# A change to a kernel

A Trainium2 kernel in raw Bass. Each change is traced through the code before it is run; then its result is given, and at the end why.

## The inputs

From the reference program:

~~~python
D_MODEL = 1024
BATCH = 1
SEQ = 1024
DEPTH = 1
MLA_HEADS = 8
MLA_NOPE = 64
MLA_ROPE = 32
MLA_V = 64
MLA_Q_RANK = 256
MLA_KV_RANK = 128
ROPE_THETA = 10000.0
DIFF_HEADS = 4
DIFF_HEAD_DIM = 64
DIFF_V = 2 * DIFF_HEAD_DIM
T5_BUCKETS = 32
T5_MAX_DIST = 128
N_EXPERTS = 32
TOP_K = 4
D_EXPERT = 1024
SWIGLU_LIMIT = 7.0
SWIGLU_ALPHA = 1.702
Q_BLOCK = 128
EXPERT_BLOCK = 128
NORM_EPS = 1e-5
NEG_INF = -1e30
OFF_KV = MLA_Q_RANK
OFF_DQ = OFF_KV + MLA_KV_RANK + MLA_ROPE
OFF_DK = OFF_DQ + DIFF_HEADS * 2 * DIFF_HEAD_DIM
OFF_DV = OFF_DK + DIFF_HEADS * 2 * DIFF_HEAD_DIM
OFF_GATE = OFF_DV + DIFF_HEADS * DIFF_V
IN_TOTAL = OFF_GATE + 2 * D_MODEL
IN_SPLITS = (OFF_KV, OFF_DQ, OFF_DK, OFF_DV, OFF_GATE)
kernel_name = "hybrid_mla_diffattn_t5_moe"
_drawn_inputs = setup_inputs
def setup_inputs(seed: int = 0) -> dict:
    key = jax.random.key(seed)
    ks = jax.random.split(key, 24)
    f32 = jnp.float32
    def nrm(k, shape, scale):
        return jax.random.normal(k, shape, f32) * scale
    mla_q_out = MLA_HEADS * (MLA_NOPE + MLA_ROPE)
    mla_kv_out = MLA_HEADS * (MLA_NOPE + MLA_V)
    x = jax.random.normal(ks[0], (BATCH, SEQ, D_MODEL), f32)
    offset = jax.random.randint(ks[1], (BATCH, 1), 0, 4096, dtype=jnp.int32)
    positions = (offset + jnp.arange(SEQ, dtype=jnp.int32)[None, :]).astype(jnp.int32)
    return {
        "x": x,
        "positions": positions,
        "norm_mix": 1.0 + nrm(ks[2], (DEPTH, D_MODEL), 0.02),
        "w_in": nrm(ks[3], (DEPTH, D_MODEL, IN_TOTAL), D_MODEL ** -0.5),
        "mla_q_norm": 1.0 + nrm(ks[4], (DEPTH, MLA_Q_RANK), 0.02),
        "w_q_b": nrm(ks[5], (DEPTH, MLA_Q_RANK, mla_q_out), MLA_Q_RANK ** -0.5),
        "mla_kv_norm": 1.0 + nrm(ks[6], (DEPTH, MLA_KV_RANK), 0.02),
        "w_kv_b": nrm(ks[7], (DEPTH, MLA_KV_RANK, mla_kv_out), MLA_KV_RANK ** -0.5),
        "diff_lambda": nrm(ks[8], (DEPTH, 4, DIFF_HEAD_DIM), 0.1),
        "diff_subln": 1.0 + nrm(ks[9], (DEPTH, DIFF_V), 0.02),
        "rel_bias": nrm(ks[10], (T5_BUCKETS, DIFF_HEADS), 0.5),
        "w_up_mla": nrm(ks[11], (DEPTH, MLA_HEADS * MLA_V, D_MODEL), (MLA_HEADS * MLA_V) ** -0.5),
        "w_up_diff": nrm(ks[12], (DEPTH, DIFF_HEADS * DIFF_V, D_MODEL), (DIFF_HEADS * DIFF_V) ** -0.5),
        "w_out": nrm(ks[13], (DEPTH, D_MODEL, D_MODEL), D_MODEL ** -0.5),
        "norm_ffn": 1.0 + nrm(ks[14], (DEPTH, D_MODEL), 0.02),
        "w_router": nrm(ks[15], (DEPTH, D_MODEL, N_EXPERTS), D_MODEL ** -0.5),
        "b_router": nrm(ks[16], (DEPTH, N_EXPERTS), 0.01),
        "w1": nrm(ks[17], (DEPTH, N_EXPERTS, D_MODEL, 2 * D_EXPERT), D_MODEL ** -0.5),
        "b1": nrm(ks[18], (DEPTH, N_EXPERTS, 2 * D_EXPERT), 0.02),
        "w2": nrm(ks[19], (DEPTH, N_EXPERTS, D_EXPERT, D_MODEL), D_EXPERT ** -0.5),
        "b2": nrm(ks[20], (DEPTH, N_EXPERTS, D_MODEL), 0.02),
        "norm_final": 1.0 + nrm(ks[21], (D_MODEL,), 0.02),
    }
def setup_inputs(seed=0):
    import zlib
    import numpy as np
    out = dict(_drawn_inputs(seed))
    spreads = {}
    factors = {'mla_q_norm': 4.626,
     'mla_kv_norm': 4.683,
     'b1': 16.43,
     'b2': 18.856,
     'norm_final': 20.755,
     'diff_subln': 16.491,
     'b_router': 3.928,
     'norm_ffn': 4.101}
    for name, (base, spread) in spreads.items():
        noise = np.random.default_rng([zlib.crc32(name.encode()), seed]).standard_normal(out[name].shape)
        drawn = base * np.exp(spread * noise) if base else spread * noise
        out[name] = __import__('jax').numpy.asarray(drawn.astype(out[name].dtype))
    for name, factor in factors.items():
        out[name] = (out[name] * factor).astype(out[name].dtype)
    return out
~~~

## The kernel

This version passes the check below. Parts that the changes do not touch are left out, as marked.

~~~python
from contextlib import ExitStack
import numpy as np
import concourse.bass as bass
from concourse import mybir
F32 = mybir.dt.float32
I32 = mybir.dt.int32
U32 = mybir.dt.uint32
ALU = mybir.AluOpType
ACT = mybir.ActivationFunctionType
AX = mybir.AxisListType.X
P = 128
SEQ = 1024
D = 1024
KT = D // P
TT = SEQ // P
HALF = 512
EPS = 1e-5
NEG = -1e30
MLA_HEADS, NOPE, ROPE, MLA_V = 8, 64, 32, 64
# ... lines 20 to 36 left out
JH = JOB // P
# ... lines 38 to 76 left out
def rope_rows():
    half = np.arange(0, ROPE, 2, dtype=np.float32) / np.float32(ROPE)
    f = np.tile(np.power(np.float32(10000.0), -half), 2 * P // ROPE)
# ... lines 80 to 95 left out
class Since:
    def __init__(self, sem, count):
        self.sem, self.count = sem, count
class Chain:
    def __init__(self, eng, sem, base=0):
        self.eng, self.sem, self.n = eng, sem, base
# ... lines 102 to 117 left out
    g.sem = lambda name: ctx.enter_context(nc.semaphore(name))
# ... lines 119 to 122 left out
    g.before = g.sb("before", [P, P])
# ... lines 124 to 159 left out
def bank(g, b, n=1):
    return g.banks[:, b * HALF:(b + n) * HALF]
DV_EARLY = 3
def stage_front(g, io):
# ... lines 164 to 174 left out
    projected, lat_out, lat_sq, lat_sum, lat_root, lat_done = (
        g.sem(n) for n in ("projected", "lat_out", "lat_sq", "lat_sum", "lat_root", "lat_done"))
    row_made, row_out, row_moved, row_flipped, bias_made, bias_masked = (
        g.sem(n) for n in ("row_made", "row_out", "row_moved", "row_flipped", "bias_made", "bias_masked"))
    g.row_made, g.row_out = row_made, row_out
    g.lat_sq, g.lat_out = lat_sq, lat_out
    value_made, value_out, angles, trig, steps = (
        g.sem(n) for n in ("value_made", "value_out", "angles", "trig", "latent_steps"))
# ... lines 183 to 200 left out
    with nc.Block() as block:
        @block.sync
        def _(sp):
# ... lines 204 to 207 left out
            half = ROPE // 2
            for to, col, n in ((0, OFF_KR, ROPE), (ROPE, OFF_KR + half, half), (ROPE + half, OFF_KR, half)):
# ... lines 210 to 332 left out
        def _(dve):
# ... lines 334 to 364 left out
            def argument(quarter, out):
                chain.step(nc.vector.tensor_scalar(turns_i, angle, 1.0 / turn, quarter, ALU.mult, ALU.add))
                chain.step(nc.vector.tensor_copy(turns, turns_i))
                src = angle
                for part in (part1, part2, part3):
                    chain.step(nc.vector.scalar_tensor_tensor(out=out, in0=turns, scalar=-float(part), in1=src, op0=ALU.mult, op1=ALU.add))
                    src = out
                chain.step(nc.vector.tensor_scalar(out, out, quarter * turn, limit, ALU.add, ALU.min))
# ... lines 373 to 375 left out
            for m in range(3):
# ... lines 377 to 381 left out
                if m == 1:
                    argument(0.25, arg_cos)
                    dve.sem_inc(angles, 1)
# ... lines 385 to 398 left out
            chain.step(nc.vector.tensor_tensor(kr, kr, rot, ALU.add))
# ... lines 400 to 435 left out
def move_pair_biases(g, io, pool):
# ... lines 437 to 441 left out
    with pool.Fori(0, TT) as i:
        for n in range(1 + DIFF_HEADS):
            pool.wait_ge(g.general_steps, GENERAL_STEPS * i + (3 + 2 + n * (1 + 2 * (BUCKETS - 1))))
            pool.sem_inc(g.carried, 1)
            pool.dma_start(io.pair_bias[n, bass.ds(i * P, P), :], v.acc if n else v.mask).then_inc(g.general_dma, 16)
            pool.wait_ge(g.general_dma, GENERAL_OUT * i + (GENERAL_IN + 16 * (n + 1)))
            pool.sem_inc(g.carried, 1)
def make_pair_biases(g, dve):
# ... lines 450 to 456 left out
    with dve.Fori(0, TT) as i:
# ... lines 458 to 461 left out
        for h in range(DIFF_HEADS):
            chain.step(nc.vector.tensor_scalar(v.acc, v.mask, v.rel[:, h:h + 1], None, ALU.add))
            for b, least in enumerate(thresholds()):
                col = b * DIFF_HEADS + h
                chain.step(nc.vector.tensor_scalar(v.tmp, v.dist, float(least), v.delta[:, col:col + 1], ALU.is_ge, ALU.mult))
                chain.step(nc.vector.tensor_tensor(v.acc, v.acc, v.tmp, ALU.add))
            dve.wait_ge(g.general_dma, GENERAL_OUT * i + (GENERAL_IN + 16 * (h + 2)))
PAIR_DMAS = 9
def load_pair(g, io, sp, hp):
# ... lines 471 to 473 left out
    half = ROPE // 2
    for k in range(2):
        for to, step, col, n in ((0, NOPE, 0, NOPE), (2 * NOPE, ROPE, NOPE, ROPE),
                                 (2 * NOPE + 2 * ROPE, ROPE, NOPE + half, half),
                                 (2 * NOPE + 2 * ROPE + half, ROPE, NOPE, half)):
# ... lines 479 to 486 left out
def side_plan():
    units = [(kind, 0, half) for kind, half in PAIR_UNITS]
    fill, done, ready, tile = [[] for u in range(MLA_STEPS)], [[] for u in range(MLA_STEPS)], [len(units)], DV_EARLY
    for p in range(MLA_HEADS // 2):
        base, spread = 2 * TT * p, ((0, 3), (1, 3), (2, 2)),
        for first in (0, 3) if p == MLA_HEADS // 2 - 1 else (0,):
            k = 0
            for r, count in spread:
                fill[base + first + r] = [(len(units), k + n) for n in range(count)]
                k += count
# ... lines 497 to 499 left out
        if p + 1 < MLA_HEADS // 2:
            for r, (kind, half) in enumerate(PAIR_UNITS):
                fill[base + TT + r] = [(len(units), n) for n in range(1 if kind == KEYS else 2)]
                done[base + TT + r].append(len(units))
                units.append((kind, p + 1, half))
            ready.append(len(units))
    return units, fill, done, ready
def stage_mla(g, io):
# ... lines 508 to 510 left out
        g.sem(n) for n in ("side_made", "side_taken", "q_rotated", "rot_steps"))
# ... lines 512 to 528 left out
    rotated = lambda n: sum(kind == ROTATE for kind, p, half in units[:n])
    unit_bank = lambda n: bank(g, (2, 3, 0, 1, 4, 5)[n] if n < len(PAIR_UNITS) else 7)
    with nc.Block() as block:
# ... lines 532 to 539 left out
        def _(pool):
            def bring_masks(general):
# ... lines 542 to 545 left out
                with pool.Fori(0, MLA_HEADS // 2) as hp:
                    for u in range(UNITS):
                        pool.wait_ge(scored, UNITS * hp + (u + 1))
                        pool.sem_inc(g.carried, 1)
                        pool.dma_start(mask[:, u % 2, :], io.pair_bias[0, (u % TT) * P:(u % TT + 1) * P, :]).then_inc(g.general_dma, 16)
                        pool.wait_ge(g.general_dma, MLA_MASKS_IN + 16 * (UNITS * hp + (u + 1)))
                        pool.sem_inc(g.carried, 1)
            either(g, pool, bring_masks)
        @block.tensor
        def _(pe):
            def attend(general):
# ... lines 557 to 560 left out
                def side(n, k):
                    kind, p, half = units[n]
                    if k == 0:
                        if n >= len(PAIR_UNITS):
                            wait_taken(n)
                        if kind == ROTATE and half == 0:
                            pe.wait_ge(w_pair, 16 * PAIR_DMAS * (p + 1))
                    cols = slice(half * HALF, (half + 1) * HALF)
# ... lines 569 to 615 left out
                for n, (kind, p, half) in enumerate(units[:len(PAIR_UNITS)]):
# ... lines 617 to 632 left out
        def _(dve):
# ... lines 634 to 638 left out
            def attend(general):
# ... lines 640 to 642 left out
                def side(n):
                    kind, p, half = units[n]
                    if kind != ROTATE:
                        return
                    cols = slice(half * HALF, (half + 1) * HALF)
# ... lines 648 to 651 left out
                    for j in range(2):
                        nc.vector.tensor_tensor(q_t[p % 2][j][NOPE:HEAD_QK, cols], rot[j * ROPE:(j + 1) * ROPE, 0, cols],
                                                rot[j * ROPE:(j + 1) * ROPE, 1, cols], ALU.add).then_inc(q_rotated, 1)
                def row_max(u):
# ... lines 656 to 658 left out
                    if general:
                        dve.wait_ge(g.general_dma, MLA_MASKS_IN + 16 * (u + 1))
                        nc.vector.tensor_tensor(s, s, mask[:, u % 2, :], ALU.add).then_inc(masked, 1)
                    else:
                        nc.vector.tensor_tensor(s[:, i * P:(i + 1) * P], s[:, i * P:(i + 1) * P], g.causal[:, :], ALU.add).then_inc(masked, 1)
# ... lines 664 to 694 left out
        def _(act):
            def attend(general):
                end, late_before = key_range(general)
                def side(n):
                    kind, p, half = units[n]
# ... lines 700 to 702 left out
                    if kind == VALUES:
                        nc.scalar.activation(at(g, V_DIFF + p * HALF, HALF), unit_bank(n), ACT.Copy).then_inc(side_taken, 1)
                        return
                    cols = slice(half * HALF, (half + 1) * HALF)
                    for j in range(2):
                        src = unit_bank(n)[j * NOPE:(j + 1) * NOPE]
                        if kind == PLAIN:
                            last = nc.scalar.activation(q_t[p % 2][j][0:NOPE, cols], src, ACT.Copy)
                        else:
                            last = nc.scalar.activation(k_t[p % 2][j][0:NOPE, cols], src, ACT.Copy, scale=MLA_SCALE)
# ... lines 713 to 718 left out
                def copy_early(u):
                    keys = min(HALF, (end(u % TT) + 1) * P)
                    act.wait_ge(turned0, u + 1)
                    nc.scalar.activation(prob_t[:, u % 2, 0:keys], bank(g, 4)[:, 0:keys], ACT.Copy).then_inc(pt_act, 1)
# ... lines 723 to 776 left out
def stage_diff(g, io):
# ... lines 778 to 788 left out
    first, second = slice(0, DIFF_DIM), slice(DIFF_DIM, P)
# ... lines 790 to 794 left out
    with nc.Block() as block:
# ... lines 796 to 802 left out
        def _(pool):
            def bring_biases(general):
# ... lines 805 to 807 left out
                with pool.Fori(0, DIFF_HEADS) as h:
                    for i in range(TT):
                        pool.wait_ge(scored, HALVES * h + (2 * i + 1))
                        pool.sem_inc(g.carried, 1)
                        pool.dma_start(pair_bias[:, i % 2, :].unsqueeze(1), io.pair_bias.rearrange("h (i p) k -> p h i k", p=P)[:, bass.ds(h + 1, 1), i, :]).then_inc(g.general_dma, 16)
                        pool.wait_ge(g.general_dma, DIFF_BIASES_IN + 16 * (TT * h + (i + 1)))
                        pool.sem_inc(g.carried, 1)
            either(g, pool, bring_biases)
        @block.tensor
        def _(pe):
            def attend(general):
# ... lines 819 to 830 left out
                def score(u, c):
# ... lines 832 to 836 left out
                    cols = slice(i * P, (i + 1) * P)
# ... lines 838 to 887 left out
        def _(dve):
# ... lines 889 to 895 left out
            nc.vector.tensor_scalar(g.lam[:, 5:6], g.lam[:, 4:5], -LAMBDA_INIT, None, ALU.add).then_inc(lam_steps, 1)
            dve.wait_ge(lam_steps, 3)
            nc.vector.tensor_copy(g.lam[:, 6:7], g.lam[:, 5:6]).then_inc(y_out, 2)
            def attend(general):
                end, late_before = key_range(general)
                ahead, fill, done = unit_plan(general)
                def low(n):
                    h, kind, c = unit_of(n, general)
                    cols, src = slice(c * HALF, (c + 1) * HALF), unit_bank(n, general)
# ... lines 905 to 914 left out
                def row_max(u):
                    h, i = divmod(u, TT)
                    keys, near = (end(i) + 1) * P, 0 if general else max(0, i - 1) * P
                    for c in range(2):
# ... lines 919 to 921 left out
                        if general:
                            dve.wait_ge(g.general_dma, DIFF_BIASES_IN + 16 * (u + 1))
                            nc.vector.tensor_tensor(sc, sc, pair_bias[:, i % 2, :], ALU.add).then_inc(biased, 1)
                        else:
                            nc.vector.tensor_tensor(sc[:, near:keys], sc[:, near:keys],
                                                    bias_t[:, h, 2 * P - (keys - near):2 * P], ALU.add).then_inc(biased, 1)
                        dve.wait_ge(biased, s + 1)
                        nc.vector.reduce_max(neg_max[:, s % HALVES:s % HALVES + 1], sc[:, 0:keys], AX, negate=True).then_inc(max_known, 1)
                def combine(u):
# ... lines 931 to 938 left out
                    nc.vector.scalar_tensor_tensor(out=prob[:, s, 0:keys], in0=prob[:, s + 1, 0:keys], scalar=share[:, i:i + 1],
                                                   in1=prob[:, s, 0:keys], op0=ALU.mult, op1=ALU.add).then_inc(combined, 1)
# ... lines 941 to 971 left out
        def _(act):
            nc.scalar.activation(g.lam[:, 2:4], g.lam[:, 0:2], ACT.Exp).then_inc(lam_steps, 1)
            def attend(general):
                end, late_before = key_range(general)
                ahead, fill, done = unit_plan(general)
                def high(n):
                    h, kind, c = unit_of(n, general)
                    cols, src = slice(c * HALF, (c + 1) * HALF), unit_bank(n, general)
                    act.wait_ge(projected, n + 1)
                    if kind == KEY:
                        k0, k1 = k_c[h % 2]
                        for out, rows in ((k0[first, cols], first), (k0[second, cols], first), (k1[second, cols], second), (k1[first, cols], second)):
                            last = nc.scalar.activation(out, src[rows], ACT.Copy)
                    else:
                        for c0, rows in ((0, first), (1, second)):
                            last = nc.scalar.activation(q_c[c0][rows, cols], src[rows], ACT.Copy, scale=DIFF_SCALE)
# ... lines 988 to 1002 left out
                def copy_early(u):
                    keys = min(HALF, (end(u % TT) + 1) * P)
                    act.wait_ge(turned0, u + 1)
                    nc.scalar.activation(prob_t[:, u % 2, 0:keys], bank(g, 4)[:, 0:keys], ACT.Copy).then_inc(pt_act, 1)
# ... lines 1007 to 1027 left out
def stage_merge(g, io):
# ... lines 1029 to 1044 left out
    with nc.Block() as block:
# ... lines 1046 to 1059 left out
        def _(pe):
# ... lines 1061 to 1072 left out
            pe.sem_inc(made, 2)
            with pe.Fori(0, KT // 2) as i:
                for s in range(2):
                    pe.wait_ge(w_tile[s], 64 * i + 64)
                    halves = [slice(h * HALF, (h + 1) * HALF) for h in range(2)]
# ... lines 1078 to 1093 left out
        def _(act):
            act.wait_ge(sub_steps, GAIN)
            nc.scalar.activation(g.ssq[:, :], g.ssq[:, :], ACT.Sqrt, scale=1.0 / DIFF_V, bias=g.eps[:, 0:1]).then_inc(sub_steps, 1)
            for n in range(0, 16, 2):
                act.wait_ge(turned, n + 1)
                if n < 8:
                    last = nc.scalar.activation(yt[:, n // 2, 0:HALF], bank(g, n % 8), ACT.Copy)
                else:
                    last = nc.scalar.activation(yt[:, n // 2, 0:HALF], bank(g, n % 8), ACT.Copy, scale=g.gain_sub[:, 1:2])
                last.then_inc(copied_a, 1)
            for k in range(KT):
                nc.scalar.activation(h_hi[:, k, :], ht[:, k, :], ACT.Copy).then_inc(h_hi_ready, 1)
            def high(s, rounds):
                act.wait_ge(w_tile[s], 64 * rounds + 64)
                nc.scalar.activation(w_parts[:, s, 0], at(g, W_MERGE + 3072 * s, 2 * SEQ).rearrange("p (b k n) -> p b k n", b=2, k=KT),
                                     ACT.Copy).then_inc(w_hi_ready, 1)
# ... lines 1110 to 1123 left out
        def _(dve):
            dve.sem_inc(merged, 2)
# ... lines 1126 to 1130 left out
            for rows in (slice(0, 16), slice(16, 32)):
# ... lines 1132 to 1148 left out
            def merge(i, last):
                for s in range(2):
                    if not (last and s == 1):
                        low(2 * i + s + 1, 1 - s)
                    for h in range(2):
# ... lines 1154 to 1158 left out
                        nc.vector.tensor_tensor(out[:, bass.ds(2 * i + s, 1), h * HALF:(h + 1) * HALF], gate[:, 2 * h, :],
                                                gate[:, 2 * h + 1, :], ALU.add).then_inc(merged, 1)
# ... lines 1161 to 1181 left out
def stage_out(g, io):
# ... lines 1183 to 1219 left out
    before, perm = at(g, ORDER + 256, JOBS)[0:JOBS], at(g, ORDER + 320, JOBS)[0:JOBS]
    rank_of, key_of = at(g, ORDER + 384, 1)[0:JOBS], at(g, ORDER + 400, 1)[0:JOBS]
    code_of = at(g, ORDER + 448, P)[0:JOBS]
    with nc.Block() as block:
# ... lines 1224 to 1285 left out
        def _(pe):
# ... lines 1287 to 1344 left out
            for t in range(TT):
# ... lines 1346 to 1352 left out
                if t == 6:
                    pe.wait_ge(keyed.sem, keyed.count + 1)
                    nc.tensor.transpose(bank(g, 3)[0:JOBS, 0:P], key, g.ident[:, :])
                    nc.tensor.transpose(bank(g, 3)[0:JOBS, P:2 * P], code, g.ident[:, :]).then_inc(counted, 1)
            pe.wait_ge(keyed.sem, keyed.count + 2)
            nc.tensor.matmul(bank(g, 0)[:, 0:JOBS], code_of, perm, start=True, stop=True).then_inc(counted, 1)
        @block.scalar
        def _(act):
# ... lines 1361 to 1376 left out
            nc.scalar.activation(gates_t, bank(g, 2, 2)[0:EXPERTS], ACT.Copy).then_inc(gates_out, 1)
            for t in range(TT):
                act.wait_ge(bias_made, t + 1)
                nc.scalar.activation(x2[:, t, :], bank(g, 4 + 2 * (t % 2), 2), ACT.Copy).then_inc(based, 1)
        @block.vector
        def _(dve):
            chain = g.chain = Chain(dve, chain_s)
            def add(t):
# ... lines 1385 to 1390 left out
                nc.vector.tensor_tensor(x2[:, t, :], bank(g, 2 * s, 2), x[:, s, :], ALU.add).then_inc(added, 1)
# ... lines 1392 to 1399 left out
            def choose(t):
                dve.wait_ge(scored, t + 1)
                nc.vector.tensor_tensor(logits[:, t, :], bank(g, 6)[:, 0:EXPERTS], b_r, ALU.add).then_inc(biased, 1)
# ... lines 1403 to 1407 left out
            def member_of(t):
                ranks = slice(t * TOP_K, (t + 1) * TOP_K)
# ... lines 1410 to 1416 left out
                nc.vector.tensor_tensor(earlier[:, t + 1, :], earlier[:, t, :], member[:, t, :], ALU.add).then_inc(ranked, 1)
                dve.wait_ge(ranked, t + 1)
            def gates_of(t):
                ranks = slice(t * TOP_K, (t + 1) * TOP_K)
# ... lines 1421 to 1427 left out
            def place_of(t):
                ranks = slice(t * TOP_K, (t + 1) * TOP_K)
                dve.wait_ge(placed, t + 1)
                chain.step(nc.vector.tensor_tensor(place[:, t, :], bank(g, 7)[:, t * EXPERTS:(t + 1) * EXPERTS], start_row, ALU.add))
# ... lines 1432 to 1438 left out
            for rows in (slice(EXPERTS, 2 * EXPERTS), slice(2 * EXPERTS, P)):
                chain.step(nc.vector.memset(at(g, B_IN + 2 * D_EXP, D)[rows], 0.0))
            dve.wait_ge(router_in, 32)
            add(0)
            for t in range(TT):
                norm(t)
                if t + 1 < TT:
                    add(t + 1)
# ... lines 1447 to 1463 left out
            for j in range(2, LIST // JOB):
                chain.step(nc.vector.scalar_tensor_tensor(out=more, in0=cnt, scalar=float(JOB * j), in1=more, op0=ALU.is_gt, op1=ALU.add))
            chain.step(nc.vector.tensor_tensor(tri2, v.tri, more.unsqueeze(1).broadcast_to([P, EXPERTS, EXPERTS]), ALU.mult))
            chain.step(nc.vector.reduce_sum(upto, tri2, AX))
            chain.step(nc.vector.tensor_scalar(g.total[:, 0:1], upto[:, EXPERTS - 1:EXPERTS], float(EXPERTS), None, ALU.add))
            chain.step(nc.vector.tensor_copy(job_e, v.job_no))
            chain.step(nc.vector.tensor_copy(job_id[:, 0:EXPERTS], v.expert_row))
            chain.step(nc.vector.tensor_scalar(job_id[:, EXPERTS:JOBS], job_e, float(EXPERTS), None, ALU.add))
# ... lines 1472 to 1477 left out
            chain.step(nc.vector.tensor_scalar(job_d, job_d, 1.0, None, ALU.add))
# ... lines 1479 to 1481 left out
            chain.step(nc.vector.scalar_tensor_tensor(out=job_d, in0=job_e, scalar=float(LIST // JOB), in1=job_d, op0=ALU.mult, op1=ALU.add))
# ... lines 1483 to 1490 left out
            chain.step(nc.vector.scalar_tensor_tensor(out=job_n, in0=job_w, scalar=-float(JOB), in1=job_n, op0=ALU.mult, op1=ALU.add))
# ... lines 1492 to 1496 left out
            chain.step(nc.vector.tensor_scalar(key[:, 0:1], key[:, 0:1], float(64 * 2 * SEQ), None, ALU.add))
            nc.vector.scalar_tensor_tensor(out=code, in0=place_f, scalar=float(CODE), in1=code, op0=ALU.mult, op1=ALU.add).then_inc(keyed.sem, 1)
            dve.wait_ge(keyed.sem, keyed.count + 1)
# ... lines 1500 to 1502 left out
            chain.step(nc.vector.tensor_scalar(b1_t[:, :, FT:], src[:, :, FT:], 1.0, None, ALU.add))
# ... lines 1504 to 1511 left out
            chain.step(nc.vector.tensor_scalar(g.job_place[:, 0:JOBS], code, 1.0 / CODE, -0.5 * MOST / CODE, ALU.mult, ALU.add))
            chain.step(nc.vector.tensor_scalar(g.job_expert[:, 0:JOBS], code, 1.0 / (CODE * LIST // JOB),
                                               -0.5 * (1 - 1.0 * (CODE - MOST) * JOB / (CODE * LIST)), ALU.mult, ALU.add))
            chain.step(nc.vector.tensor_copy(place_f, g.job_place[:, 0:JOBS]))
            chain.step(nc.vector.scalar_tensor_tensor(out=g.job_count[:, 0:JOBS], in0=place_f, scalar=-float(CODE), in1=code, op0=ALU.mult, op1=ALU.add))
# ... lines 1517 to 1547 left out
def stage_experts(g, io):
# ... lines 1549 to 1554 left out
    y_made, yg_dve, yg_act = (g.sem("moe_" + n) for n in ("y_made", "yg_dve", "yg_act"))
    act_hi_ready, act_lo_ready, w_hi_ready, w_lo_ready, piece_used = (
        g.sem("moe_" + n) for n in ("act_hi_ready", "act_lo_ready", "w_hi_ready", "w_lo_ready", "piece_used"))
    low_out, joined = Since(g.lat_sq, 6), Since(g.lat_out, 3)
    w1, w2 = weight_slots(g)
    xg, yg = tiled(g, XG, JH, D), tiled(g, YG, JH, D)
    xt, act_t = tiled(g, XT, KT, JOB), tiled(g, ACT_T, FT, JOB)
    glu, sig, lin = (tiled(g, EG + n * HALF, 2, JOB) for n in range(3))
    low_sums, low_added = at(g, EG, D)[0:P // 2], Since(g.row_made, 3)
# ... lines 1564 to 1577 left out
    weight = lambda n, h: g.entries[:, bass.ds(2 * JH * n + (2 * h + 1), 1)]
# ... lines 1579 to 1581 left out
    with nc.Block() as block:
# ... lines 1583 to 1612 left out
        def _(pool):
# ... lines 1614 to 1616 left out
            def find_rows(n, seen):
                nc.gpsimd.tensor_copy(rows_in, ent.bitcast(I32)[:, bass.ds(n, 1), :, 0]).then_inc(rows_known, 1)
                pool.wait_ge(rows_known, seen)
                pool.sem_inc(g.carried, 1)
            def scatter(halves):
                for h in range(JH):
                    rows = P if h < halves else FEW
                    pool.indirect_dma_start(out=io.acc, out_offset=bass.IndirectOffsetOnAxis(ap=rows_out[0:rows, h:h + 1], axis=0),
                                            in_=yg[0:rows, h, :], in_offset=None, compute_op=ALU.add,
                                            bounds_check=ROWS - 1, oob_is_err=True).then_inc(scattered, 16)
            def by_halves(n, step):
                count = pool.value_load(g.job_count[0:1, bass.ds(n, 1)], min_val=0, max_val=SEQ)
                with pool.If(count > P):
                    step(2)
                with pool.Else():
                    step(1)
            pool.sem_inc(yg_free, 1)
            load_entries(1)
            pool.wait_ge(g.acc_out, 16 * TT)
            for t in range(TT):
                pool.indirect_dma_start(out=io.acc, out_offset=bass.IndirectOffsetOnAxis(ap=g.row_ids[:, t:t + 1], axis=0),
                                        in_=x2[:, t, :], in_offset=None, compute_op=ALU.add,
                                        bounds_check=ROWS - 1, oob_is_err=True).then_inc(scattered, 16)
            pool.wait_ge(scattered, 16 * TT)
            total = pool.value_load(g.total[0:1, 0:1], min_val=EXPERTS, max_val=JOBS)
            with pool.Fori(0, JOBS) as n:
                with pool.If(total > n):
                    pool.wait_ge(ent_in, 16 * n + 32)
                    pool.wait_ge(x_turned, 4 * n + 4)
# ... lines 1646 to 1652 stand in the diff
                    pool.sem_inc(g.carried, 1)
                    by_halves(n, scatter)
                    pool.wait_ge(scattered, 32 * n + (16 * TT + 32))
                    pool.sem_inc(yg_free, 1)
                with pool.Else():
                    pool.nop()
            pool.wait_ge(ent_in, 16 * total + 32)
        @block.tensor
        def _(pe):
            def turn_x(halves):
                for k in range(KT):
                    for h in range(halves):
                        last = nc.tensor.transpose(bank(g, 4 + k // 2)[:, (k % 2) * JOB + h * P:(k % 2) * JOB + (h + 1) * P],
# ... lines 1666 to 1671 stand in the diff
                        last = nc.tensor.matmul(bank(g, 2 * (c % 2) + s)[:, a * JOB:a * JOB + P], w1[c][:, s, k, a * P:(a + 1) * P],
                                                xt[:, k, 0:P], start=(k == 0), stop=(k == KT - 1))
                last.then_inc(made, 1)
            def first_wide(n, c, s, rows):
# ... lines 1676 to 1681 stand in the diff
                        last = nc.tensor.matmul(sums[:, 0, :], first_part[p][:, 1, k, :], x_hi[:, k, :], start=False, stop=(k == KT - 1),
                                                skip_group_check=rows < JOB or k == KT - 1)
                    if a == 0:
                        last.then_inc(slot_used.sem, 1)
                last.then_inc(made, 1)
            def turn_next(n, next_count):
                pe.wait_ge(gathered, 32 * n + 64)
                with pe.If(next_count > P):
                    turn_x(2)
                with pe.Else():
                    turn_x(1)
            def job(n, wide, count, next_count):
                pe.wait_ge(xt_dve, 2 * n + 2)
                pe.wait_ge(xt_act, 4 * n + 4)
                for c in range(4):
                    pe.wait_ge(g.w_in[c], 32 * n + 32)
                    if c >= 2:
                        pe.wait_ge(act_ready, 4 * n + (c - 1))
# ... lines 1700 to 1710 stand in the diff
                            first_wide(n, c, s, MID)
                if not wide:
                    turn_next(n, next_count)
                halves = 2 if wide else 1
                if wide:
                    pe.sem_inc(piece_used, 2)
                pe.wait_ge(act_lo_ready, 4 * n + 3)
                for c in range(2):
                    for q in range(4 * c, 4 * c + 4):
                        pe.wait_ge(w_lo_ready, 8 * n + (q + 1))
                        if q == 3:
                            pe.wait_ge(act_lo_ready, 4 * n + 4)
                            if wide:
                                turn_next(n, next_count)
# ... lines 1725 to 1730 left out
                        for h in range(halves):
# ... lines 1732 to 1734 left out
                            else:
                                with pe.If(count > MID):
# ... lines 1737 to 1747 left out
            with nc.Fori(0, JOBS, engines=[mybir.EngineType.PE], hint_back_edge=True) as n:
                with pe.If(total > n):
                    count = pe.value_load(g.job_count[0:1, bass.ds(n, 1)], min_val=0, max_val=SEQ)
                    next_count = pe.value_load(g.job_count[0:1, bass.ds(n + 1, 1)], min_val=0, max_val=SEQ)
                    with pe.If(count < P + 1):
                        job(n, False, count, next_count)
                    with pe.Else():
                        job(n, True, count, next_count)
                with pe.Else():
                    pe.nop()
        def first_free(eng, n, p):
            if p % 2 == 0:
                eng.wait_ge(slot_used.sem, USES * n + (slot_used.count + p // 2 + 1))
            else:
                eng.wait_ge(made, 8 * n + (p + 1) // 2)
        def second_free(eng, n, q):
            if q % 4 < 3:
                eng.wait_ge(slot_used.sem, USES * n + (slot_used.count + W1_PIECES // 2 + 3 * (q // 4) + q % 4 + 1))
# ... lines 1766 to 1768 left out
        def _(act):
            def take_x(n, wide):
                if wide:
                    for k in range(KT):
                        if k % 2 == 0:
                            act.wait_ge(x_turned, 4 * n + (k // 2 + 1))
                        last = nc.scalar.activation(x_hi[:, k, :], bank(g, 4 + k // 2)[:, (k % 2) * JOB:(k % 2 + 1) * JOB], ACT.Copy,
# ... lines 1776 to 1779 left out
                for k in range(KT // 2, KT):
                    if k % 2 == 0:
                        act.wait_ge(x_turned, 4 * n + k // 2 + 1)
                    nc.scalar.activation(xt[:, k, 0:P], bank(g, 4 + k // 2)[:, (k % 2) * JOB:(k % 2) * JOB + P], ACT.Copy,
                                         scale=g.gain_ffn[:, k:k + 1]).then_inc(xt_act, 1)
            def high(n, q, wide):
# ... lines 1786 to 1791 left out
                if not wide and q >= 6:
                    act.wait_ge(piece_used, 2 * n + (q - 5))
                nc.scalar.activation(second_part(q, wide)[:, 0], piece_of(q), ACT.Copy).then_inc(w_hi_ready, 1)
            def first_high(n, p):
                if p % 4 == 0:
                    act.wait_ge(g.w_in[p // 4], 32 * n + 32)
                if p >= 4:
                    first_free(act, n, p - 4)
                nc.scalar.activation(first_part[p][:, 0], first_of(p), ACT.Copy).then_inc(v_hi_ready.sem, 1)
            def job(n, wide, count, next_count):
                def split(i):
                    if i < W1_PIECES:
                        first_high(n, i)
                    else:
                        high(n, i - W1_PIECES, True)
                w = JOB if wide else P
# ... lines 1808 to 1815 stand in the diff
                for c in range(4):
                    if wide:
                        split(4 * c + 4)
                        take_low(c, 0)
                        split(4 * c + 5)
                    act.wait_ge(g_ready, 8 * n + 2 * c + 2)
                    nc.scalar.activation(sig[:, :, 0:w], glu[:, :, 0:w], ACT.Sigmoid, scale=ALPHA).then_inc(s_ready, 1)
                    if wide:
                        split(4 * c + 6)
                        take_low(c, 1)
                        split(4 * c + 7)
                    act.wait_ge(act_ready, 4 * n + (c + 1))
                    nc.scalar.activation(act_hi[:, 2 * c:2 * c + 2, 0:w], act_t[:, 2 * c:2 * c + 2, 0:w], ACT.Copy).then_inc(act_hi_ready, 1)
                    if not wide and c < 3:
                        high(n, 2 * c, False)
                        high(n, 2 * c + 1, False)
                if wide:
                    for q in range(4, 6):
                        high(n, q, wide)
                    with act.If(next_count > P):
                        take_x(n + 1, True)
                    with act.Else():
                        take_x(n + 1, False)
                else:
                    take_x(n + 1, False)
                for q in range(6, 8):
                    high(n, q, wide)
                def next_high():
                    with act.If(next_count > P):
                        for p in range(3):
                            second_free(act, n, p + 4)
                            first_high(n + 1, p)
                    with act.Else():
                        act.nop()
                def whole(halves):
                    act.wait_ge(yg_free, n + 1)
                    for h in range(halves):
                        act.wait_ge(y_made, 4 * n + (3 + h if wide else 4))
                        nc.scalar.activation(yg[:, h, HALF:], bank(g, 2 + h), ACT.Copy, scale=weight(n, h)).then_inc(yg_act, 1 if wide else 2)
                if not wide:
# ... lines 1856 to 1866 stand in the diff
                    nc.scalar.activation(low_sums[:, HALF:], bank(g, 3)[P // 2:P], ACT.Copy).then_inc(yg_act, 1)
            act.sem_inc(yg_act, 2)
            first_high(0, 0)
            take_x(0, True)
            for p in range(1, 3):
                first_high(0, p)
            total = act.value_load(g.total[0:1, 0:1], min_val=EXPERTS, max_val=JOBS)
            with act.Fori(0, JOBS) as n:
                with act.If(total > n):
                    count = act.value_load(g.job_count[0:1, bass.ds(n, 1)], min_val=0, max_val=SEQ)
                    next_count = act.value_load(g.job_count[0:1, bass.ds(n + 1, 1)], min_val=0, max_val=SEQ)
                    with act.If(count > P):
                        job(n, True, count, next_count)
                    with act.Else():
                        job(n, False, count, next_count)
# ... lines 1882 to 1890 left out
        def _(dve):
# ... lines 1892 to 1908 left out
                nc.vector.tensor_tensor(part[:, 1], piece_of(q), part[:, 0], ALU.subtract).then_inc(w_lo_ready, 1)
            def first_low(n, p):
                dve.wait_ge(v_hi_ready.sem, W1_PIECES * n + (v_hi_ready.count + p + 1))
                nc.vector.tensor_tensor(first_part[p][:, 1], first_of(p), first_part[p][:, 0], ALU.subtract).then_inc(v_lo_ready.sem, 1)
            def job(n, wide, count, next_count, expert):
                def split(i):
                    if i < W1_PIECES:
                        first_low(n, i)
                    else:
                        low(n, i - W1_PIECES, True)
                w = JOB if wide else P
                if wide:
                    first_low(n, 3)
                else:
# ... lines 1923 to 1929 stand in the diff
                    last.then_inc(joined.sem, 1)
                    dve.wait_ge(joined.sem, 8 * n + (joined.count + 2 * c + s + 1))
                    nc.vector.tensor_scalar(dst, dst, limit, None, ALU.min).then_inc(ready, 2)
                def plain(c, s):
                    dst, ready, limit = ((glu, g_ready, LIMIT), (lin, l_ready, LIMIT + 1.0))[s]
                    dve.wait_ge(made, 8 * n + 2 * c + s + 1)
                    for a in range(2):
                        nc.vector.tensor_scalar(dst[:, a, 0:w], bank(g, 2 * (c % 2) + s)[:, a * JOB:a * JOB + w],
                                                b1_t[:, bass.ds(expert, 1), s * FT + 2 * c + a], limit, ALU.add, ALU.min).then_inc(ready, 1)
                for c in range(4):
                    if wide:
                        split(4 * c + 4)
                        join(c, 0)
                        split(4 * c + 5)
# ... lines 1944 to 1958 left out
                    fs = slice(2 * c, 2 * c + 2)
# ... lines 1960 to 1962 left out
                    if wide:
                        with dve.If(count > MID):
                            low_act(act_lo[:, fs, 0:JOB], slice(0, JOB)).then_inc(act_lo_ready, 1)
                        with dve.Else():
                            low_act(act_lo[:, fs, 0:P], slice(0, P))
                            low_act(act_hi[:, fs, MID:JOB], slice(P, MID)).then_inc(act_lo_ready, 1)
                    else:
                        low_act(act_lo[:, fs, 0:P], slice(0, P)).then_inc(act_lo_ready, 1)
# ... lines 1971 to 1977 left out
                        take_x(n + 1, True)
                    with dve.Else():
                        take_x(n + 1, False)
                else:
                    take_x(n + 1, False)
                for q in range(6, 8):
                    low(n, q, wide)
                def next_low():
                    with dve.If(next_count > P):
                        for p in range(3):
                            first_low(n + 1, p)
                    with dve.Else():
                        dve.nop()
                def whole(halves):
# ... lines 1992 to 1998 stand in the diff
                        dve.sem_inc(low_added.sem, 2)
# ... lines 2000 to 2020 stand in the diff
                first_low(0, p)
            total = dve.value_load(g.total[0:1, 0:1], min_val=EXPERTS, max_val=JOBS)
            with dve.Fori(0, JOBS) as n:
                with dve.If(total > n):
                    expert = dve.value_load(g.job_expert[0:1, bass.ds(n, 1)], min_val=0, max_val=EXPERTS - 1)
                    count = dve.value_load(g.job_count[0:1, bass.ds(n, 1)], min_val=0, max_val=SEQ)
                    next_count = dve.value_load(g.job_count[0:1, bass.ds(n + 1, 1)], min_val=0, max_val=SEQ)
                    with dve.If(count > P):
                        job(n, True, count, next_count, expert)
                    with dve.Else():
                        job(n, False, count, next_count, expert)
                with dve.Else():
                    dve.nop()
            dve.wait_ge(end.gain_in, 16)
# ... lines 2035 to 2089 left out
~~~

## The check

Each version is built for the chip and then run in the instruction-level simulator with its race detector on. The run must end, and the outputs must be finite and agree with the reference within bounds. A version can fail by a data race, a semaphore race, a deadlock, NaN or inf, wrong values, a read of memory that it has not written, or a refusal by the build. The simulator fills memory that was never written with NaN and refuses most reads of bytes that still belong to an earlier tile.

## Change 1, to the kernel above

~~~diff
--- before.py
+++ after.py
@@ -1646,7 +1646,7 @@
                     find_rows(n + 1, 2 * n + 2)
                     by_halves(n + 1, lambda halves: gather_rows(g, io, pool, halves))
                     load_entries(n + 2)
-                    pool.wait_ge(yg_dve, 2 * n + 4)
+                    pool.wait_ge(yg_dve, 3 * n + 6)
                     pool.wait_ge(yg_act, 2 * n + 4)
                     nc.gpsimd.tensor_copy(rows_out, ent.bitcast(I32)[:, bass.ds(n, 1), :, 0]).then_inc(rows_known, 1)
                     pool.wait_ge(rows_known, 2 * n + 3)
@@ -1666,6 +1666,13 @@
                                                    xg[:, h, k * P:(k + 1) * P], g.ident[:, :])
                     if k % 2 == 1:
                         last.then_inc(x_turned, 1)
+            def bank_free(n, b):
+                if b < 2:
+                    pe.wait_ge(yg_dve, 3 * n + (b + 1))
+                else:
+                    pe.wait_ge(yg_act, 2 * n + (b - 1))
+                if b == 3:
+                    pe.wait_ge(yg_dve, 3 * n + 3)
             def first_narrow(n, c, s):
                 for a in range(2):
                     for k in range(KT):
@@ -1676,6 +1683,8 @@
                 for a in range(2):
                     p = 4 * c + 2 * s + a
                     pe.wait_ge(v_lo_ready.sem, W1_PIECES * n + (v_lo_ready.count + p + 1))
+                    if c == 0:
+                        bank_free(n, 2 * s + a)
                     sums = wide_sums(c, s, a)
                     for k in range(KT):
                         nc.tensor.matmul(sums[:, :, 0:rows], first_part[p][:, 0, k, :], x_both[:, :, k, 0:rows], start=(k == 0), stop=(k == KT - 1))
@@ -1700,11 +1709,9 @@
                     for s in range(2):
                         if not wide:
                             if c < 2:
-                                pe.wait_ge((yg_dve, yg_act)[c], 2 * n + (s + 1))
+                                bank_free(n, 2 * c + s)
                             first_narrow(n, c, s)
                             continue
-                        if c == 0:
-                            pe.wait_ge((yg_dve, yg_act)[s], 2 * n + 2)
                         with pe.If(count > MID):
                             first_wide(n, c, s, JOB)
                         with pe.Else():
@@ -1808,8 +1815,10 @@
                 if wide:
                     first_high(n, 3)
                 else:
-                    act.sem_inc(low_out.sem, 8)
+                    act.sem_inc(low_out.sem, 9)
                 def take_low(c, s):
+                    if c == 0 and s == 0:
+                        act.wait_ge(yg_dve, 3 * n + 3)
                     act.wait_ge(made, 8 * n + 2 * c + s + 1)
                     b = 4 * (c % 2) + 2 * s
                     nc.scalar.activation((glu, lin)[s], bank(g, b, 2).rearrange("p (a y t) -> p a y t", a=2, y=2)[:, :, 1, :], ACT.Copy).then_inc(low_out.sem, 1)
@@ -1856,11 +1865,12 @@
                     whole(1)
                     return
                 with act.If(count > MID):
+                    act.sem_inc(low_out.sem, 1)
                     next_high()
                     whole(2)
                 with act.Else():
                     act.wait_ge(y_made, 4 * n + 2)
-                    nc.scalar.activation(low_sums[:, 0:HALF], bank(g, 1)[P // 2:P], ACT.Copy)
+                    nc.scalar.activation(low_sums[:, 0:HALF], bank(g, 1)[P // 2:P], ACT.Copy).then_inc(low_out.sem, 1)
                     next_high()
                     whole(1)
                     act.wait_ge(y_made, 4 * n + 4)
@@ -1923,7 +1933,7 @@
                     dve.sem_inc(joined.sem, 8)
                 def join(c, s):
                     dst, ready, limit = ((glu, g_ready, LIMIT), (lin, l_ready, LIMIT + 1.0))[s]
-                    dve.wait_ge(low_out.sem, 8 * n + (low_out.count + 2 * c + s + 1))
+                    dve.wait_ge(low_out.sem, 9 * n + (low_out.count + 2 * c + s + 1))
                     for a in range(2):
                         last = nc.vector.scalar_tensor_tensor(out=dst[:, a, :], in0=wide_sums(c, s, a)[:, 0, :], scalar=b1_t[:, bass.ds(expert, 1), s * FT + 2 * c + a],
                                                               in1=dst[:, a, :], op0=ALU.add, op1=ALU.add)
@@ -1992,7 +2002,7 @@
                     dve.wait_ge(yg_free, n + 1)
                     for h in range(halves):
                         dve.wait_ge(y_made, 4 * n + (1 + h if wide else 2))
-                        nc.vector.tensor_scalar(yg[:, h, 0:HALF], bank(g, h), weight(n, h), None, ALU.mult).then_inc(yg_dve, 1 if wide else 2)
+                        nc.vector.tensor_scalar(yg[:, h, 0:HALF], bank(g, h), weight(n, h), None, ALU.mult).then_inc(yg_dve, h + 1 if wide else 3)
                 if wide:
                     with dve.If(count > MID):
                         whole(2)
@@ -2000,21 +2010,24 @@
                         next_low()
                     with dve.Else():
                         whole(1)
+                        upper = slice(0, P // 2)
+                        def add_low(c):
+                            half = low_sums[:, c * HALF:(c + 1) * HALF]
+                            return nc.vector.tensor_tensor(half, half, bank(g, 1 + 2 * c)[upper], ALU.add)
+                        dve.wait_ge(low_out.sem, 9 * n + (low_out.count + 9))
+                        add_low(0).then_inc(yg_dve, 1)
                         next_low()
                         dve.wait_ge(yg_act, 2 * n + 4)
-                        upper = slice(0, P // 2)
-                        for c in range(2):
-                            last = nc.vector.tensor_tensor(low_sums[:, c * HALF:(c + 1) * HALF], low_sums[:, c * HALF:(c + 1) * HALF],
-                                                           bank(g, 1 + 2 * c)[upper], ALU.add)
-                        last.then_inc(low_added.sem, 1)
+                        add_low(1).then_inc(low_added.sem, 1)
+                        dve.wait_ge(yg_dve, 3 * n + 5)
                         dve.wait_ge(low_added.sem, 2 * n + (low_added.count + 1))
                         nc.vector.tensor_scalar(yg[upper, 1, :], low_sums, weight(n, 1)[upper], None, ALU.mult).then_inc(yg_dve, 1)
-                        dve.wait_ge(yg_dve, 2 * n + 4)
+                        dve.wait_ge(yg_dve, 3 * n + 6)
                         dve.sem_inc(low_added.sem, 1)
                 else:
                     whole(1)
                     dve.sem_inc(low_added.sem, 2)
-            dve.sem_inc(yg_dve, 2)
+            dve.sem_inc(yg_dve, 3)
             first_low(0, 0)
             take_x(0, True)
             for p in range(1, 3):
~~~

### Trace

1. Hunks in order.
   - Pool waits `yg_dve` at `3 * n + 6` instead of `2 * n + 4`.
   - PE gains `bank_free(n, b)` on `yg_dve` and `yg_act`.
   - `first_wide` calls it for c = 0, per accumulator bank.
   - The narrow path calls it for c < 2; the old waits on (yg_dve, yg_act) go.
   - ACT: the narrow job adds 9 to `low_out`, and `take_low(0, 0)` waits `yg_dve`.
   - ACT's tail: `low_out` rises by one in both count branches.
   - DVE: `join` counts nine per job, and `whole` adds `h + 1` or 3.
   - DVE's MID tail: the bank 1 addition moves before `next_low`, with new waits.
   - The initial `yg_dve` is 3.

2. Does `yg_dve` rise by 3 on every path?
   - Above MID, h = 0 adds 1 and h = 1 adds 2.
   - Narrow adds 3.
   - In the middle case, `whole(1)` adds 1, `add_low(0)` adds 1 and the final product adds 1.
   - From 3, job 0 ends at 6, job 1 at 9, and job n at 3n+6. Pool's `3 * n + 6` is therefore the full job. The printed waits on `yg_dve` all use the new scale.

3. Does `bank_free` release a bank too early? Before job n, job n-1 moved the count from 3n to 3n+3.
   - Bank 0 needs 3n+1. The first increment sits on the read of `bank(g, 0)`.
   - Bank 1 needs 3n+2. Above MID, only the h = 1 read (to 3n+3) meets it. In the middle case `add_low(0)`, which reads bank 1, gives exactly 3n+2. Narrow gives 3n+3.
   - Bank 2 needs `yg_act` 2n+1, the h = 0 copy of `bank(g, 2 + h)`; a narrow job gives 2n+2.
   - Bank 3 needs 2n+2 and also `yg_dve` 3n+3. In the middle case the DVE reads bank 3 in `add_low(1)`, and the later product that gives 3n+3 follows a wait on `low_added`. Both readers are done.
   - Job 0: the initial 3 and 2 meet all four.

4. Does `2 * s + a` name the bank that `wide_sums` writes? `take_low` reads `bank(g, b, 2)` with `b = 4 * (c % 2) + 2 * s`, split with a outermost, so accumulator a of (0, s) is bank 2s+a. For c = 0 these are banks 0 to 3. The narrow `2 * c + s` equals its `2 * (c % 2) + s`. The definition of `wide_sums` is left out, but this read fixes its layout.

5. ACT also reads bank 1, rows 64 to 127, in the middle case. Can PE overwrite them? PE needs 3n+2, raised by `add_low(0)`, which first waits `low_out` for the ninth increment, carried by that ACT copy. The same wait separates the two engines' reads of bank 1. The copy waits `y_made` 4n+2, the count that `whole(2)` uses for bank 1, so the matmuls into it are done.

6. Buffers at EG: `glu` is EG to EG+512, `sig` the next 512, and `low_sums` covers both. PE can now start job n before the previous product has read `low_sums`. Does ACT overwrite it?
   - `take_low(0, 0)` writes `glu` but first waits `yg_dve` 3n+3, the product's completion.
   - `take_low(0, 1)` writes `lin`, outside the area.
   - `sig` comes later on ACT.
   - In a narrow job the DVE writes `glu` after its own wait at `3 * n + 6`, and ACT writes `sig` after `g_ready`. This closes.

7. The in-place sums on the DVE: the VectorE page says the pipeline drain does not make a same-engine read after a write safe. The product reads both halves. `add_low(0)` is covered by `dve.wait_ge(yg_dve, 3 * n + 5)`: 3n+3 plus two increments. `add_low(1)` is covered by the wait on `low_added`. The right half of `low_sums` comes from ACT under `yg_act` 2n+4. Operands are one PSUM and one SBUF tensor, as before.

8. Can the new waits form a cycle?
   - Middle job n-1: ACT copies bank 1, runs `next_high`, then its `whole(1)` and the last copy.
   - DVE runs `whole(1)`, waits for the copy, adds, runs `next_low` on ACT's next parts, then waits `yg_act`. ACT waits for no DVE increment of that tail.
   - In job n, ACT's `split(4)` needs PE to use part 0. PE needs bank 0 (3n+1) and `v_lo_ready` from `next_low`.
   - ACT then waits 3n+3, which DVE reaches from ACT work of job n-1.
   - PE's s = 1 banks also need only tails of job n-1. No cycle.

9. `low_out` per job: eight `take_low` plus one, or a `sem_inc` of 9 for narrow. `9 * n` in `join` matches. Above MID, is `sem_inc(low_out.sem, 1)` ahead of unfinished `take_low` work? ACT has waited `act_ready` 4n+4, which follows the joins that consumed all eight, so it is not.

10. Middle followed by narrow: the ninth increment rides on an activation, and the next narrow job raises 9 by `act.sem_inc`. Could that meet DVE's wait for the ninth?
    - Between them ACT passes `yg_free` and `y_made` 4n+3 and 4n+4. Neither depends on the copy's completion.
    - The PSUM page says a sequencer instruction waits only for earlier dispatch. Formally, the `sem_inc` could therefore land before the copy completes.
    - By program order, the copy is followed by two more bank copies, each held by later y matmuls, so in any plausible run the copy is long finished. ScalarE's queue is strict FIFO.
    - What the detector assumes for `sem_inc` after an engine instruction on the same engine is not shown. This stays a possible semaphore race, not a certain one.

11. Are the `yg_dve` increments themselves ordered? After the initial `sem_inc` all come from DVE instructions, on a strict FIFO queue. After a wide job, the counts 3n+1 and 3n+2 come from different instructions of one engine in program order.

12. Weighing: counts, banks and reuse of `low_sums` all close. The riskiest new access is ACT's write of `glu` while the previous product may still read `low_sums`, closed by `act.wait_ge(yg_dve, 3 * n + 3)`. The residual doubt is the narrow `act.sem_inc(low_out.sem, 9)` after a middle job, which would show as a semaphore race. A pass is the more likely forecast.

Verdict before the run: it passes the check (chance of passing: 64 in 100).

### Result

The version failed with a semaphore race.

~~~text
SemaphoreRace: Activation (I-15097) increments semaphore 141:lat_sq from 114 to 123 and is not ordered after DVE (I-15688)'s wait for it >= 114, which can be met by Activation (I-15063) (incremented it to 114) and also by this update: on hardware the wait may pass after either.
~~~

## Trying a fix

Step 10 found it. In the message, `lat_sq` is `low_out`: 114 is 9·11 + 6 + 9, job 11's ninth increment, and 114 to 123 is narrow job 12's `act.sem_inc(low_out.sem, 9)`. That increment needs a wait for the counted ones; the other `low_out` increments are ordered.

~~~diff
--- before.py
+++ after.py
@@ -1816,4 +1816,5 @@
                     first_high(n, 3)
                 else:
+                    act.wait_ge(low_out.sem, 9 * n + low_out.count)
                     act.sem_inc(low_out.sem, 9)
                 def take_low(c, s):
~~~

For job 12 the new wait is 9·12 + 6 = 114, so the increment of nine follows the copy that met the DVE's wait. For n = 0 it gives 6, the starting count. Only ACT's earlier increments are awaited, and every path adds nine, so no cycle appears. The remaining risk is a second fault behind this one, in the moved addition or the per-bank waits; their counts close, so a pass is likely. Chance of passing: 85 in 100.

The patched version passed the check.

The run confirms that the race is gone and that no second fault shows; it was not on a chip. The added wait cures the fault with a real order. It gives up only ACT's freedom to raise nine before the copy completes. "That increment needs a wait for the counted ones" is too strong: a wait for something that the DVE signals after passing its own wait would also do. No other printed place needs mending.

## Why change 1 failed

By the rule for a wait for at least a count, an increment that the wait did not count is safe when it is ordered after the wait, or after the increments that the wait counted. The head increment had neither.

Before the change, the DVE's last `low_out` wait of a wide job was in `join`, ahead of the `act_ready` that ACT awaits at `4 * n + (c + 1)`. The ninth wait lies past that point.

On a chip, an early nine would let `add_low(0)` read `low_sums` too soon. The PSUM page says a sequencer instruction waits only for earlier dispatch, but whether the copy could still be unfinished is unclear; not run.

The trace in hindsight. Step 10 found the exact pair, a middle job followed by a narrow one, left it as a possible race, and discounted it with "in any plausible run the copy is long finished". That is a timing argument, not an ordering. It asked the right question, whether the copy had completed before the `sem_inc`, and the patched version supplies that order. It did not ask the second one, whether the DVE had already passed its wait, which would have been enough as well.

The printed code gives neither order: between the ninth increment and the `sem_inc`, ACT waits on `yg_free` and `y_made`, and neither follows the copy's completion or anything that the DVE signals after its wait. Strict FIFO order in the engine's queue does not hold back a sequencer's `sem_inc`. Step 12 then listed the race as residual doubt and forecast a pass.

Step 9 holds, both in its sums and in the order of the above-MID `sem_inc` against `take_low`.

To carry over. When a new wait for at least a count is added, check that every increment which it does not count, a bulk `sem_inc` included, is ordered after the wait or after the increments that the wait counts; plausible timing does not order them.
